# A change to a kernel

A Trainium2 kernel in Tile. Each change is traced through the code before it is run; then its result is given, and at the end why.

## The inputs

From the reference program:

~~~python
D_MODEL = 1024
BATCH = 1
SEQ = 1024
DEPTH = 1
N_HEADS = 8
HEAD_DIM = 64
N_KV = 2
GROUP = N_HEADS // N_KV
ROT_DIM = HEAD_DIM // 4
ROPE_THETA = 500000.0
CMP_BLOCK = 32
CMP_STRIDE = 16
CMP_HIDDEN = 4 * HEAD_DIM
SEL_BLOCK = 64
SEL_TOPK = 16
WINDOW = 512
Q_BLOCK = 128
N_NSA_BRANCHES = 3
ATTN_WIDTH = N_HEADS * HEAD_DIM
KV_WIDTH = N_KV * HEAD_DIM
POOL_WIDTH = 512
POOL_WINDOWS = (2, 4, 8, 16)
POOL_GROUP = POOL_WIDTH // len(POOL_WINDOWS)
D_FF = 4 * D_MODEL
IN_SIZES = (ATTN_WIDTH, 6 * KV_WIDTH, N_NSA_BRANCHES * N_HEADS, POOL_WIDTH, 2 * D_MODEL)
IN_WIDTH = sum(IN_SIZES)
EPS = 1e-6
NEG_INF = -1e30
FORCE_SCORE = 1e4
kernel_name = "nsa_pool_gated_hybrid_block"
_drawn_inputs = setup_inputs
def setup_inputs(seed: int = 0) -> dict:
    key = jax.random.key(seed)
    ks = jax.random.split(key, 20)
    f32 = jnp.float32
    def nrm(k, shape, fan_in):
        return jax.random.normal(k, shape, f32) * (fan_in ** -0.5)
    def gain(k, shape):
        return 1.0 + 0.05 * jax.random.normal(k, shape, f32)
    L = DEPTH
    return {
        "x": jax.random.normal(ks[0], (BATCH, SEQ, D_MODEL), f32),
        "norm_mix": gain(ks[1], (L, D_MODEL)),
        "w_in": nrm(ks[2], (L, D_MODEL, IN_WIDTH), D_MODEL),
        "cmp_pe_k": 0.02 * jax.random.normal(ks[3], (L, CMP_BLOCK, HEAD_DIM), f32),
        "cmp_pe_v": 0.02 * jax.random.normal(ks[4], (L, CMP_BLOCK, HEAD_DIM), f32),
        "cmp_k_w1": nrm(ks[5], (L, CMP_BLOCK * HEAD_DIM, CMP_HIDDEN), CMP_BLOCK * HEAD_DIM),
        "cmp_k_w2": nrm(ks[6], (L, CMP_HIDDEN, HEAD_DIM), CMP_HIDDEN),
        "cmp_v_w1": nrm(ks[7], (L, CMP_BLOCK * HEAD_DIM, CMP_HIDDEN), CMP_BLOCK * HEAD_DIM),
        "cmp_v_w2": nrm(ks[8], (L, CMP_HIDDEN, HEAD_DIM), CMP_HIDDEN),
        "w_branch_attn": nrm(ks[9], (L, ATTN_WIDTH, D_MODEL), ATTN_WIDTH),
        "pool_w": nrm(ks[10], (L, len(POOL_WINDOWS), POOL_GROUP, POOL_GROUP), POOL_GROUP),
        "pool_scale": 1.0 + 0.1 * jax.random.normal(ks[11], (L, POOL_WIDTH), f32),
        "w_branch_pool": nrm(ks[12], (L, POOL_WIDTH, D_MODEL), POOL_WIDTH),
        "w_out": nrm(ks[13], (L, D_MODEL, D_MODEL), D_MODEL),
        "norm_mlp": gain(ks[14], (L, D_MODEL)),
        "w_ff1": nrm(ks[15], (L, D_MODEL, D_FF), D_MODEL),
        "w_ff2": nrm(ks[16], (L, D_FF, D_MODEL), D_FF),
        "norm_final": gain(ks[17], (D_MODEL,)),
    }
def setup_inputs(seed=0):
    import zlib
    import numpy as np
    out = dict(_drawn_inputs(seed))
    spreads = {}
    factors = {'cmp_pe_k': 200.0, 'cmp_pe_v': 8.0}
    for name, (base, spread) in spreads.items():
        noise = np.random.default_rng([zlib.crc32(name.encode()), seed]).standard_normal(out[name].shape)
        drawn = base * np.exp(spread * noise) if base else spread * noise
        out[name] = __import__('jax').numpy.asarray(drawn.astype(out[name].dtype))
    for name, factor in factors.items():
        out[name] = (out[name] * factor).astype(out[name].dtype)
    return out
~~~

## The kernel

This version passes the check below.

~~~python
from contextlib import ExitStack
import numpy as np
import concourse.bass as bass
import concourse.tile as tile
from concourse import mybir
F32 = mybir.dt.float32
F32R = mybir.dt.float32r
BF16 = mybir.dt.bfloat16
AF = mybir.ActivationFunctionType
ALU = mybir.AluOpType
AX = mybir.AxisListType
PSUM = bass.MemoryType.PSUM
DRAM = bass.MemoryType.DRAM
P = 128
S = 1024
D = 1024
NT = S // P
NK = D // P
HALF = 512
NH = 8
DH = 64
NG = 2
NCB = 64
WT = 4
FF = 4096
EPS = 1e-6
NEG = -1e30
C_Q, C_KC, C_VS, C_KW, C_GATE, C_POOL, C_GA, C_GB = 0, 512, 896, 1024, 1280, 1304, 1816, 2840
def build(tc, a, out, dbg=None):
    nc = tc.nc
    dbg = dbg or {}
    SUB, ADD, MUL, MAX = ALU.subtract, ALU.add, ALU.mult, ALU.max
    def f(ap):
        return ap.bitcast(F32)
    def dump(name, ap):
        if name in dbg:
            nc.sync.dma_start(dbg[name], ap)
    root = ExitStack()
    def pool(stack, name, bufs=1, space=None, side=None):
        kw = dict(name=name, bufs=bufs, reuse_waits="tile")
        if space is DRAM:
            kw.pop("reuse_waits")
        if space is not None:
            kw["space"] = space
        if side is not None:
            kw["side"] = side
        return stack.enter_context(tc.tile_pool(**kw))
    def mm3(ps, terms, first=True, last=True):
        n = len(terms)
        for i, (sh, sl, mh, ml) in enumerate(terms):
            nc.tensor.matmul(ps, lhsT=sh, rhs=mh, start=first and i == 0, stop=False)
            nc.tensor.matmul(ps, lhsT=sh, rhs=ml, start=False, stop=False)
            nc.tensor.matmul(ps, lhsT=sl, rhs=mh, start=False, stop=last and i == n - 1)
    def sub(eng, lo, src, hi):
        eng.tensor_tensor(lo, src, f(hi), op=SUB)
    cp = pool(root, "const")
    xgp = pool(root, "xg")
    dram = pool(root, "dram", space=DRAM)
    gmix = cp.tile([P, NK], F32, name="gmix")
    nc.sync.dma_start(gmix, a["norm_mix"])
    XH = [xgp.tile([P, S], F32R, tag=f"xh{k}", name=f"xh{k}") for k in range(NK)]
    XL = [xgp.tile([P, S], F32R, tag=f"xl{k}", name=f"xl{k}") for k in range(NK)]
    ident = cp.tile([P, P], F32, name="ident")
    identb = cp.tile([P, P], BF16, name="identb")
    maskb = cp.tile([P, 2, P], BF16, name="maskb")
    cmpmask = cp.tile([P, NT, NCB], BF16, name="cmpmask")
    cosT = cp.tile([P, NT, 8], F32, name="cosT")
    sinT = cp.tile([P, NT, 8], F32, name="sinT")
    cosC = cp.tile([P, 8], F32, name="cosC")
    sinC = cp.tile([P, 8], F32, name="sinC")
    invcnt = cp.tile([P, 4, 16], F32, name="invcnt")
    vcol = cp.tile([P, 1], F32, name="vcol")
    peT = cp.tile([P, 2, 16], F32, name="peT")
    pscale = cp.tile([P, 4], F32, name="pscale")
    gmlp = cp.tile([P, NK], F32, name="gmlp")
    gfin = cp.tile([P, NK], F32, name="gfin")
    ones = cp.tile([P, P], F32, name="ones")
    ss = cp.tile([P, NT], F32, name="ss")
    rcol = cp.tile([P, NT], F32, name="rcol")
    rhalf = cp.tile([P, NT], F32, name="rhalf")
    req = cp.tile([P, NT], F32, name="req")
    sg = cp.tile([P, NT, 24], F32, name="sg")
    rB = cp.tile([P, S], F32, name="rB")
    def rsqrt(y, src, wk, n):
        ms = wk.tile([P, NT], F32, name="rs_ms", bufs=2)[:, :n]
        sq = wk.tile([P, NT], F32, name="rs_sq", bufs=2)[:, :n]
        y0 = wk.tile([P, NT], F32, name="rs_y", bufs=2)[:, :n]
        t0 = wk.tile([P, NT], F32, name="rs_t", bufs=2)[:, :n]
        nc.vector.tensor_scalar(ms, src, 1.0 / D, EPS, op0=MUL, op1=ADD)
        nc.scalar.activation(sq, ms, AF.Sqrt)
        nc.vector.reciprocal(y0, sq)
        nc.vector.tensor_tensor(t0, y0, y0, op=MUL)
        nc.vector.tensor_tensor(t0, t0, ms, op=MUL)
        nc.vector.tensor_scalar(t0, t0, -0.5, 1.5, op0=MUL, op1=ADD)
        nc.vector.tensor_tensor(y, y0, t0, op=MUL)
    def bcast(dst, col, ps, wk):
        for j in range(4):
            dg = wk.tile([P, P], F32, name="diag", bufs=1)
            nc.vector.tensor_scalar(dg, ident, col[:, j:j + 1], None, op0=MUL)
            nc.tensor.matmul(ps[:, j * P:(j + 1) * P], lhsT=ones, rhs=dg, start=True, stop=True)
        nc.scalar.copy(dst, ps)
    def rope(eng, v, nh, cos, sin, wk):
        cb = cos[:, None, None, :].to_broadcast([P, nh, 2, 8])
        sb = sin[:, None, :].to_broadcast([P, nh, 8])
        A = wk.tile([P, 8, 2, 8], F32, name="ropeA", bufs=2)[:, :nh]
        B = wk.tile([P, 8, 2, 8], F32, name="ropeB", bufs=2)[:, :nh]
        x = v[:, :, 0:16].rearrange("p h (b e) -> p h b e", b=2)
        eng.tensor_tensor(A, x, cb, op=MUL)
        eng.tensor_tensor(B[:, :, 0], x[:, :, 1], sb, op=MUL)
        eng.tensor_tensor(B[:, :, 1], x[:, :, 0], sb, op=MUL)
        eng.tensor_tensor(x[:, :, 0], A[:, :, 0], B[:, :, 0], op=SUB)
        eng.tensor_tensor(x[:, :, 1], A[:, :, 1], B[:, :, 1], op=ADD)
    def cols(w, c0, n, k0=0, nk=NK):
        return w[k0 * P:(k0 + nk) * P, c0:c0 + n].rearrange("(k p) c -> p k c", p=P)
    strm = pool(root, "strm")
    def load(src, lo_eng=None, blk=None):
        _, na, n = src.shape
        raw = strm.tile([P, 1024], F32, tag="wraw", name="wraw", bufs=2)
        if blk is None:
            hi = strm.tile([P, 1024], F32R, tag="whi", name="whi", bufs=2)
            lo = strm.tile([P, 1024], F32R, tag="wlo", name="wlo", bufs=2)
        else:
            hi = blk.tile([P, 560], F32R, tag="bhi", name="bhi", bufs=5)
            lo = blk.tile([P, 560], F32R, tag="blo", name="blo", bufs=5)
        v, h, l = raw[:, :na * n], hi[:, :na * n], lo[:, :na * n]
        nc.sync.dma_start(v.rearrange("p (a n) -> p a n", a=na), src)
        nc.scalar.copy(h, v)
        sub(lo_eng or nc.gpsimd, l, v, h)
        return h.rearrange("p (a n) -> p a n", a=na), l.rearrange("p (a n) -> p a n", a=na)
    attn = ExitStack()
    vk = pool(attn, "vk")
    vst = [vk.tile([P, NT, NG, P], F32R, name=f"vst{b}") for b in range(2)]
    vch = vk.tile([DH, NG, P], F32R, name="vch")
    kds = vk.tile([P, NG, NCB + S], F32R, name="kds")
    kdw = vk.tile([P, NG, S], F32R, name="kdw")
    qd = [dram.tile([P, 2 * NH * DH], F32, name=f"qd{t}") for t in range(NT)]
    gbd = [[dram.tile([P, HALF], F32, name=f"gbd{m}_{h}") for h in range(2)] for m in range(NK)]
    tad = [[dram.tile([P, HALF], F32, name=f"tad{m}_{h}") for h in range(2)] for m in range(NK)]
    kvctx = ExitStack()
    kvp = pool(kvctx, "kv", side="right")
    kvA = kvp.tile([P, NT, 512], F32, name="kvA")
    blkctx = ExitStack()
    blk = pool(blkctx, "blk")
    with ExitStack() as st:
        pa = pool(st, "pa")
        ps0 = pool(st, "ps0", bufs=8, space=PSUM)
        acc = [ps0.tile([P, HALF], F32, name="acc0") for _ in range(NT)]
        for k in range(NK):
            xr = pa.tile([P, S], F32, name="xr", bufs=3)
            wr = pa.tile([P, HALF], F32, name="wr", bufs=2)
            wh = pa.tile([P, HALF], F32R, name="wh", bufs=3)
            wl = pa.tile([P, HALF], F32R, name="wl", bufs=3)
            nc.sync.dma_start(wr, a["w_in"][k * P:(k + 1) * P, C_KC:C_KC + HALF])
            nc.sync.dma_start(xr, a["xT"][k * P:(k + 1) * P, :])
            nc.scalar.copy(wh, wr)
            sub(nc.gpsimd, wl, wr, wh)
            for h in range(2):
                sl = slice(h * HALF, (h + 1) * HALF)
                nc.vector.tensor_scalar(XH[k][:, sl], xr[:, sl], gmix[:, k:k + 1], None, op0=MUL)
                nc.vector.scalar_tensor_tensor(XL[k][:, sl], xr[:, sl], gmix[:, k:k + 1], f(XH[k][:, sl]),
                                               op0=MUL, op1=SUB)
            for t in range(NT):
                sl = slice(t * P, (t + 1) * P)
                mm3(acc[t], [(XH[k][:, sl], XL[k][:, sl], wh, wl)], first=k == 0, last=k == NK - 1)
            if k == 0:
                for t_, n_ in ((ident, "ident"), (identb, "identb"), (maskb, "maskb"), (cmpmask, "cmpmask"),
                               (cosT, "cosT"), (sinT, "sinT"), (cosC, "cosC"), (sinC, "sinC"),
                               (invcnt, "invcnt"), (vcol, "vcol"), (peT, "peT"), (pscale, "pool_scale"),
                               (gmlp, "norm_mlp"), (gfin, "norm_final")):
                    nc.sync.dma_start(t_, a[n_])
                nc.gpsimd.memset(ones, 1.0)
            xt = pa.tile([P, D], F32, name="xt", bufs=2)
            nc.sync.dma_start(xt, a["x"][k * P:(k + 1) * P, :])
            nc.scalar.activation(xt, xt, AF.Square, accum_out=ss[:, k:k + 1])
        rsqrt(rcol, ss, pa, NT)
        nc.vector.tensor_scalar(rhalf, rcol, 0.5, None, op0=MUL)
        nc.vector.tensor_scalar(req, rcol, 0.125, None, op0=MUL)
        for t in range(NT):
            rc = rcol[:, t:t + 1]
            nc.scalar.activation(kvA[:, t, 0:384], acc[t][:, 0:384], AF.Copy, scale=rc)
            vv = acc[t][:, 384:512].rearrange("p (g d) -> p g d", g=NG)
            nc.vector.tensor_scalar(vst[0][:, t, :, 0:DH], vv, rc, None, op0=MUL)
            nc.vector.scalar_tensor_tensor(vst[0][:, t, :, DH:P], vv, rc, f(vst[0][:, t, :, 0:DH]),
                                           op0=MUL, op1=SUB)
    psTctx = ExitStack()
    psT = pool(psTctx, "psT", bufs=2, space=PSUM)
    def dup(ap):
        n = ap.shape[1]
        return ap[:, :, None, :].to_broadcast([P, n, 2, DH])
    with ExitStack() as st:
        psF = pool(st, "psF", bufs=4, space=PSUM)
        psH = pool(st, "psH", bufs=2, space=PSUM)
        wkA = pool(st, "wkA", side="right")
        def compress(kv):
            X = wkA.tile([P, 16, NG, NCB], F32, name="X")
            Xh = wkA.tile([P, 16, NG, NCB], F32R, name="Xh")
            Xl = wkA.tile([P, 16, NG, NCB], F32R, name="Xl")
            nc.gpsimd.memset(X[DH:P, :, :, NCB - 1:NCB], 0.0)
            for t4 in range(NT // 4):
                ps = psT.tile([P, HALF], F32, name="psT")
                for j in range(4):
                    nc.tensor.transpose(ps[:, j * P:(j + 1) * P], kvA[:, 4 * t4 + j, kv * P:(kv + 1) * P], ident)
                for jj in range(2):
                    rows = slice(jj * DH, (jj + 1) * DH)
                    c0 = 32 * t4 - jj
                    lo = 1 if c0 < 0 else 0
                    for g in range(NG):
                        src = ps[g * DH:(g + 1) * DH].rearrange("p (b l) -> p l b", l=16)[:, :, lo:]
                        dst = X[rows, :, g, c0 + lo:c0 + 32]
                        pe = peT[rows, kv][:, :, None].to_broadcast([DH, 16, 32 - lo])
                        nc.vector.tensor_tensor(dst, src, pe, op=ADD)
            hid = psH.tile([P, HALF], F32, name="psH")[:, :256]
            w1 = a["cmp_k_w1" if kv == 0 else "cmp_v_w1"]
            for c in range(4):
                cs = slice(4 * c, 4 * c + 4)
                nc.scalar.copy(Xh[:, cs], X[:, cs])
                sub(nc.vector, Xl[:, cs], X[:, cs], Xh[:, cs])
                wh, wl = load(w1[:, cs, :], nc.vector if c % 2 else nc.gpsimd)
                mm3(hid, [(Xh[:, 4 * c + l].rearrange("p g b -> p (g b)"),
                           Xl[:, 4 * c + l].rearrange("p g b -> p (g b)"), wh[:, l], wl[:, l])
                          for l in range(4)], first=c == 0, last=c == 3)
            w2 = wkA.tile([P, 2, DH], F32, name="w2", bufs=1)
            w2h = wkA.tile([P, 2, DH], F32R, name="w2h", bufs=1)
            w2l = wkA.tile([P, 2, DH], F32R, name="w2l", bufs=1)
            nc.sync.dma_start(w2, cols(a["cmp_k_w2" if kv == 0 else "cmp_v_w2"], 0, DH, 0, 2))
            nc.scalar.copy(w2h, w2)
            sub(nc.gpsimd, w2l, w2, w2h)
            g1 = wkA.tile([P, 256], F32, name="g1", bufs=1)
            g2 = wkA.tile([P, 256], F32, name="g2", bufs=1)
            nc.scalar.activation(g1, hid, AF.Square)
            nc.vector.tensor_scalar(g1, g1, 0.044715, 1.0, op0=MUL, op1=ADD)
            nc.vector.tensor_tensor(g1, g1, hid, op=MUL)
            nc.scalar.activation(g2, g1, AF.Tanh, scale=0.7978845608028654)
            nc.vector.scalar_tensor_tensor(g1, g2, 1.0, hid, op0=ADD, op1=MUL)
            hps = psH.tile([P, HALF], F32, name="psH")[:, :256].rearrange("p (c r) -> p c r", c=2)
            for c in range(2):
                nc.tensor.transpose(hps[:, c], g1[:, c * P:(c + 1) * P], ident)
            hh = wkA.tile([P, 2, P], F32R, name="hh", bufs=1)
            hl = wkA.tile([P, 2, P], F32R, name="hl", bufs=1)
            nc.scalar.copy(hh, hps)
            nc.vector.tensor_tensor(hl, hps, f(hh), op=SUB)
            cps = psH.tile([P, HALF], F32, name="psH")[:, :DH]
            mm3(cps, [(hh[:, c], hl[:, c], w2h[:, c], w2l[:, c]) for c in range(2)])
            if kv == 0:
                kc = wkA.tile([P, 2, DH], F32, name="kc", bufs=1)
                for e in range(2):
                    nc.scalar.activation(kc[:, e], cps, AF.Copy, scale=0.5)
                rope(nc.vector, kc, 2, cosC, sinC, wkA)
                dump("kcmp", kc[:, 0])
                tp = psH.tile([P, HALF], F32, name="psH")[:, :P]
                nc.tensor.transpose(tp, kc.rearrange("p e d -> p (e d)"), ident)
                tp = tp.rearrange("p (g b) -> p g b", g=NG)
                kh = kds[:, :, 0:NCB]
                nc.scalar.copy(kh, tp)
                nc.vector.tensor_tensor(kh[DH:P], tp[DH:P], f(kh[DH:P]), op=SUB)
            else:
                vc = wkA.tile([P, DH], F32, name="vc", bufs=1)
                vh = wkA.tile([P, P], F32R, name="vh", bufs=1)
                nc.scalar.activation(vc, cps, AF.Copy, scale=0.5)
                dump("vcmp", vc)
                nc.scalar.copy(vh[:, 0:DH], vc)
                sub(nc.vector, vh[:, DH:P], vc, vh[:, 0:DH])
                for g in range(NG):
                    nc.vector.tensor_copy(vch[:, g], f(vh[g * DH:(g + 1) * DH]))
        def keys(t, br, dst):
            c0 = 256 + 128 * br
            ps = psT.tile([P, HALF], F32, name="psT")[:, :P]
            rope(nc.vector, kvA[:, t, c0:c0 + 128].rearrange("p (h d) -> p h d", d=DH), NG, cosT[:, t], sinT[:, t], wkA)
            nc.tensor.transpose(ps, kvA[:, t, c0:c0 + P], ident)
            for g in range(NG):
                src = ps[g * DH:(g + 1) * DH]
                nc.scalar.copy(dst[0:DH, g], src)
                nc.vector.tensor_tensor(dst[DH:P, g], src, f(dst[0:DH, g]), op=SUB)
        def block_w(c0, n):
            return [load(cols(a["w_in"], c0, n, 2 * c, 2), nc.vector, blk) for c in range(4)]
        def block2(w):
            for t in range(NT):
                sl = slice(t * P, (t + 1) * P)
                ps = psF.tile([P, HALF], F32, name="psF")
                mm3(ps[:, :280], [(XH[k][:, sl], XL[k][:, sl], w[k // 2][0][:, k % 2], w[k // 2][1][:, k % 2])
                                  for k in range(NK)])
                rc = rcol[:, t:t + 1]
                nc.scalar.activation(kvA[:, t, 384:512], ps[:, 0:128], AF.Copy, scale=rc)
                vv = ps[:, 128:256].rearrange("p (g d) -> p g d", g=NG)
                nc.vector.tensor_scalar(vst[1][:, t, :, 0:DH], vv, rc, None, op0=MUL)
                nc.vector.scalar_tensor_tensor(vst[1][:, t, :, DH:P], vv, rc, f(vst[1][:, t, :, 0:DH]),
                                               op0=MUL, op1=SUB)
                nc.scalar.activation(sg[:, t], ps[:, 256:280], AF.Tanh, scale=rhalf[:, t:t + 1])
                keys(t, 1, kdw[:, :, t * P:(t + 1) * P])
            nc.vector.tensor_scalar(sg, sg, 0.5, 0.5, op0=MUL, op1=ADD)
        def qblock(b):
            w = block_w(b * 256, 256)
            for t in range(NT):
                sl = slice(t * P, (t + 1) * P)
                ps = psF.tile([P, HALF], F32, name="psF")
                mm3(ps[:, :256], [(XH[k][:, sl], XL[k][:, sl], w[k // 2][0][:, k % 2], w[k // 2][1][:, k % 2])
                                  for k in range(NK)])
                q = wkA.tile([P, 4, 2, DH], F32, name="q", bufs=2)
                nc.scalar.activation(q, dup(ps[:, :256].rearrange("p (h d) -> p h d", d=DH)), AF.Copy,
                                     scale=req[:, t:t + 1])
                rope(nc.gpsimd, q.rearrange("p h e d -> p (h e) d"), 8, cosT[:, t], sinT[:, t], wkA)
                nc.sync.dma_start(qd[t][:, b * 512:(b + 1) * 512], q.rearrange("p h e d -> p (h e d)"))
                if b == 0:
                    keys(t, 0, kds[:, :, NCB + t * P:NCB + (t + 1) * P])
                elif t in (2, 5):
                    hf = t // 3
                    bcast(rB[:, hf * HALF:(hf + 1) * HALF], rcol[:, 4 * hf:4 * hf + 4],
                          psH.tile([P, HALF], F32, name="psH"), wkA)
        w2b = block_w(C_KW, 280)
        compress(0)
        compress(1)
        block2(w2b)
        qblock(0)
        qblock(1)
        dump("kds", f(kds))
        dump("kdw", f(kdw))
        dump("vst0", f(vst[0]))
        dump("vst1", f(vst[1]))
        dump("sg", sg)
        dump("rB", rB)
    kvctx.close()
    blkctx.close()
    with ExitStack() as st:
        psF = pool(st, "psF2", bufs=4, space=PSUM)
        wb = pool(st, "wb")
        mxh = wb.tile([P, 4, S], F32R, name="mxh")
        mxl = wb.tile([P, 4, S], F32R, name="mxl")
        pwh = wb.tile([P, 4, P], F32R, name="pwh")
        pwl = wb.tile([P, 4, P], F32R, name="pwl")
        with ExitStack() as st2:
            wu = pool(st2, "wu")
            PADS = 16
            pwr = wu.tile([P, PADS + S], F32, name="s", bufs=3)[:, :4 * P].rearrange("p (g d) -> p g d", g=4)
            nc.sync.dma_start(pwr, a["pool_w"].rearrange("g c d -> c g d"))
            nc.scalar.copy(pwh, pwr)
            sub(nc.gpsimd, pwl, pwr, pwh)
            def pool_in(m):
                wh, wl = load(cols(a["w_in"], C_POOL + m * P, P))
                u = wu.tile([P, PADS + S], F32, name="u", bufs=2)
                nc.gpsimd.memset(u[:, :PADS], 0.0)
                for hf in range(2):
                    sl = slice(hf * HALF, (hf + 1) * HALF)
                    ps = psF.tile([P, HALF], F32, name="psF")
                    mm3(ps, [(wh[:, k], wl[:, k], XH[k][:, sl], XL[k][:, sl]) for k in range(NK)])
                    nc.vector.tensor_tensor(u[:, PADS + hf * HALF:PADS + (hf + 1) * HALF], ps, rB[:, sl], op=MUL)
                w = 2 << m
                cur, sh = u, 1
                while sh < w:
                    nxt = wu.tile([P, PADS + S], F32, name="s", bufs=3)
                    b0 = 2 * sh if 2 * sh < PADS else PADS
                    nc.vector.tensor_tensor(nxt[:, b0:], cur[:, b0:], cur[:, b0 - sh:PADS + S - sh], op=ADD)
                    cur, sh = nxt, 2 * sh
                pl = wu.tile([P, PADS + S], F32, name="s", bufs=3)[:, :S]
                p16 = wu.tile([P, 16], F32, name="p16", bufs=1)
                nc.vector.scalar_tensor_tensor(pl[:, 16:], cur[:, PADS + 16:], 1.0 / w, u[:, PADS + 16:],
                                               op0=MUL, op1=SUB)
                nc.vector.tensor_tensor(p16, cur[:, PADS:PADS + 16], invcnt[:, m], op=MUL)
                nc.vector.tensor_tensor(pl[:, :16], p16, u[:, PADS:PADS + 16], op=SUB)
                plh = wu.tile([P, S], F32R, name="plh", bufs=1)
                pll = wu.tile([P, S], F32R, name="pll", bufs=1)
                nc.scalar.copy(plh, pl)
                sub(nc.vector, pll, pl, plh)
                return m, plh, pll
            def pool_mix(m, plh, pll):
                for hf in range(2):
                    sl = slice(hf * HALF, (hf + 1) * HALF)
                    ps = psF.tile([P, HALF], F32, name="psF")
                    mm3(ps, [(pwh[:, m], pwl[:, m], plh[:, sl], pll[:, sl])])
                    nc.scalar.activation(mxh[:, m, sl], ps, AF.Copy, scale=pscale[:, m:m + 1])
                    nc.vector.scalar_tensor_tensor(mxl[:, m, sl], ps, pscale[:, m:m + 1], f(mxh[:, m, sl]),
                                                   op0=MUL, op1=SUB)
            wg = pool(st2, "wg", side="right")
            prev = None
            for m in (3, 2, 1, 0):
                cur = pool_in(m)
                if prev is not None:
                    pool_mix(*prev)
                prev = cur
            for m in range(NK):
                gh, gl = load(cols(a["w_in"], C_GB + m * P, P))
                bh, bl = load(cols(a["w_branch_pool"], m * P, P, 0, 4))
                zz = []
                for hf in range(2):
                    sl = slice(hf * HALF, (hf + 1) * HALF)
                    ps = psF.tile([P, HALF], F32, name="psF")
                    mm3(ps, [(gh[:, k], gl[:, k], XH[k][:, sl], XL[k][:, sl]) for k in range(NK)])
                    z = wg.tile([P, HALF], F32, name="z", bufs=3)
                    nc.vector.tensor_tensor(z, ps, rB[:, sl], op=MUL)
                    nc.scalar.activation(z, z, AF.Tanh, scale=0.5)
                    zz.append(z)
                if m == 0:
                    pool_mix(*prev)
                for hf in range(2):
                    sl = slice(hf * HALF, (hf + 1) * HALF)
                    ps = psF.tile([P, HALF], F32, name="psF")
                    mm3(ps, [(bh[:, k], bl[:, k], mxh[:, k, sl], mxl[:, k, sl]) for k in range(4)])
                    gb = wg.tile([P, HALF], F32, name="gb", bufs=2)
                    nc.vector.scalar_tensor_tensor(gb, zz[hf], 1.0, ps, op0=ADD, op1=MUL)
                    nc.sync.dma_start(gbd[m][hf], gb)
    octx = ExitStack()
    op = pool(octx, "o", side="right")
    oT = op.tile([P, 4, S], F32, name="oT")
    with ExitStack() as st:
        wk = pool(st, "wkB")
        psS = pool(st, "psS", bufs=2, space=PSUM)
        psO = pool(st, "psO", bufs=1, space=PSUM)
        oacc = psO.tile([P, 2, 2, P], F32, name="oacc")
        psG = pool(st, "psG", bufs=1, space=PSUM)
        def ga_terms():
            for m in range(NK):
                gh, gl = load(cols(a["w_in"], C_GA + m * P, P))
                for hf in range(2):
                    sl = slice(hf * HALF, (hf + 1) * HALF)
                    ps = psG.tile([P, HALF], F32, name="psG")
                    for k in range(NK):
                        mm3(ps, [(gh[:, k], gl[:, k], XH[k][:, sl], XL[k][:, sl])], k == 0, k == NK - 1)
                        if k < NK - 1:
                            yield
                    z = wk.tile([P, HALF], F32, name="z", bufs=2)
                    nc.vector.tensor_tensor(z, ps, rB[:, sl], op=MUL)
                    nc.scalar.activation(z, z, AF.Tanh, scale=0.5)
                    nc.sync.dma_start(tad[m][hf], z)
                    yield
        def load_q(i, g):
            qi = wk.tile([P, HALF], F32, name="qi", bufs=2)
            nc.sync.dma_start(qi, qd[i][:, g * HALF:(g + 1) * HALF])
            return qi
        def split_q(qi):
            ps = psT.tile([P, HALF], F32, name="psT").rearrange("p (h n) -> p h n", h=4)
            for h in range(4):
                nc.tensor.transpose(ps[:, h], qi[:, h * P:(h + 1) * P], ident)
            qh = wk.tile([P, 4, P], F32R, name="qh", bufs=2)
            ql = wk.tile([P, 4, P], F32R, name="ql", bufs=2)
            nc.scalar.copy(qh, ps)
            nc.vector.tensor_tensor(ql, ps, f(qh), op=SUB)
            return qh, ql
        def scores(ps, q, kd, masks):
            nc.tensor.matmul(ps, lhsT=q[0], rhs=kd, start=True, stop=False)
            nc.tensor.matmul(ps, lhsT=q[1], rhs=kd, start=False, stop=not masks)
            for n, (c, w, m) in enumerate(masks):
                nc.tensor.matmul(ps[:, c:c + w], lhsT=identb, rhs=m, start=False, stop=n == len(masks) - 1)
        diag, far = maskb[:, 0], maskb[:, 1]
        def softmax_part(u, e, j, v, p):
            nm, sm = u["nm"][:, e, j:j + 1], u["sm"][:, e, j:j + 1]
            flat = len(v.shape) == 2
            nc.vector.tensor_reduce(nm, v, axis=AX.X if flat else AX.XY, op=MAX, negate=True)
            nc.scalar.activation(p if flat else p.rearrange("p (a n) -> p a n", a=2), v, AF.Exp, bias=nm, accum_out=sm)
        def unit_sel(u, e):
            i, g = u["i"], u["g"]
            ns = (i + 1) * P
            ks, cm, q = kds[:, g, :], cmpmask[:, i], u["q"][e]
            s = psS.tile([P, 2, HALF], F32, name="psS")
            pS = wk.tile([P, NCB + S], F32, name="pS", bufs=4)
            u["pS"].append(pS)
            hs = ns // 2
            if i == NT - 1:
                scores(s[:, 0, :], q, ks[:, NCB:NCB + hs], [])
                scores(s[:, 1, :], q, ks[:, NCB + hs:NCB + ns], [(hs - P, P, diag)])
                sv = s
            elif NCB + ns <= HALF:
                scores(s[:, 0, :NCB + ns], q, ks[:, :NCB + ns], [(0, NCB, cm), (NCB + ns - P, P, diag)])
                sv = s[:, 0, NCB:NCB + ns]
            else:
                scores(s[:, 0, :NCB + hs], q, ks[:, :NCB + hs], [(0, NCB, cm)])
                scores(s[:, 1, NCB:NCB + hs], q, ks[:, NCB + hs:NCB + ns], [(hs - P, P, diag)])
                sv = s[:, :, NCB:NCB + hs]
            softmax_part(u, e, 1, sv, pS[:, NCB:NCB + ns])
            if i < NT - 1:
                softmax_part(u, e, 0, s[:, 0, 0:NCB], pS[:, :NCB])
        def unit_win(u, e):
            i, g = u["i"], u["g"]
            nw = u["nw"]
            kw, q = kdw[:, g, u["w0"] * P:(i + 1) * P], u["q"][e]
            w = psS.tile([P, 2, HALF], F32, name="psS")
            pW = wk.tile([P, 5 * P], F32, name="pW", bufs=4)
            u["pW"].append(pW)
            hw = nw // 2
            if nw < HALF:
                wv = w[:, 0, :nw]
                scores(wv, q, kw, [(nw - P, P, diag)])
            else:
                scores(w[:, 0, :hw], q, kw[:, :hw], [(0, P, far)] if i >= WT else [])
                if i == NT - 1:
                    scores(w[:, 0, HALF - NCB:], q, kds[:, g, 0:NCB], [(0, NCB, cmpmask[:, i])])
                scores(w[:, 1, :hw], q, kw[:, hw:], [(hw - P, P, diag)])
                wv = w[:, :, :hw]
            softmax_part(u, e, 2, wv, pW[:, :nw])
            if i == NT - 1:
                softmax_part(u, e, 0, w[:, 0, HALF - NCB:], u["pS"][e][:, :NCB])
            if e == 1:
                ns = (i + 1) * P
                h0 = 2 * u["hp"]
                c = u["cc"]
                nc.vector.tensor_scalar(c, u["sm"], 1e-30, None, op0=MAX)
                nc.vector.reciprocal(c, c)
                nc.vector.tensor_tensor(c, c, sg[:, i].rearrange("p (b h) -> p h b", b=3)[:, h0:h0 + 2], op=MUL)
                if i == 0:
                    nc.vector.tensor_scalar(c[:, :, 0], c[:, :, 0], vcol, None, op0=MUL)
                for e_ in range(2):
                    pS, pW = u["pS"][e_], u["pW"][e_]
                    nc.vector.tensor_scalar(pS[:, NCB:NCB + ns], pS[:, NCB:NCB + ns], c[:, e_, 1:2], None, op0=MUL)
                    nc.vector.tensor_scalar(pS[:, :NCB], pS[:, :NCB], c[:, e_, 0:1], None, op0=MUL)
                    nc.gpsimd.tensor_tensor(pW[:, :nw], pW[:, :nw], c[:, e_, 2:3].to_broadcast([P, nw]), op=MUL)
        def units_a(i, hp, q):
            w0 = max(0, i - WT)
            u = dict(i=i, hp=hp, g=hp // 2, w0=w0, nw=(i + 1 - w0) * P, pS=[], pW=[],
                     q=[(q[0][:, 2 * (hp % 2) + e], q[1][:, 2 * (hp % 2) + e]) for e in range(2)])
            for n in ("nm", "sm", "cc"):
                u[n] = wk.tile([P, 2, 3], F32, name=n, bufs=3)
            return u, [lambda e=e, fn=fn: fn(u, e) for e in range(2) for fn in (unit_sel, unit_win)]
        ngrp = [0]
        def units_b(u):
            i, hp, g, nw, w0 = (u[n] for n in ("i", "hp", "g", "nw", "w0"))
            blocks = [(u["pS"], NCB + b * P, vst[0][:, b, g], P) for b in range(i + 1)]
            blocks += [(u["pW"], b * P, vst[1][:, w0 + b, g], P) for b in range(nw // P)]
            blocks.append((u["pS"], 0, vch[:, g], NCB))
            o = oacc[:, hp % 2]
            nb = len(blocks)
            groups = [blocks[b0:b0 + 2] for b0 in range(0, nb, 2)]
            parts = {}
            def tr(gi):
                bl = groups[gi]
                n = len(bl)
                ps = psT.tile([P, HALF], F32, name="psT").rearrange("p (b e n) -> p b e n", b=2, e=2)
                for j, (src, c0, _, _) in enumerate(bl):
                    for e in range(2):
                        nc.tensor.transpose(ps[:, j, e], src[e][:, c0:c0 + P], ident)
                ph = wk.tile([P, 2, 2, P], F32R, name="ph", bufs=3)
                pl = wk.tile([P, 2, 2, P], F32R, name="pl", bufs=3)
                nc.scalar.copy(ph[:, :n], ps[:, :n])
                ngrp[0] += 1
                nc.vector.tensor_tensor(pl[:, :n], ps[:, :n], f(ph[:, :n]), op=SUB)
                parts[gi] = (ph, pl)
            def pv(gi):
                ph, pl = parts.pop(gi)
                for j, (_, _, v, rows) in enumerate(groups[gi]):
                    b = 2 * gi + j
                    nc.tensor.matmul(o, lhsT=v, rhs=ph[:rows, j], start=b == 0, stop=False)
                    nc.tensor.matmul(o, lhsT=v, rhs=pl[:rows, j], start=False, stop=b == nb - 1)
                if gi == len(groups) - 1:
                    ot = wk.tile([P, 2, P], F32, name="ot", bufs=2)
                    nc.scalar.copy(ot[DH:P], o[DH:P])
                    for e in range(2):
                        nc.vector.tensor_tensor(oT[e * DH:(e + 1) * DH, hp, i * P:(i + 1) * P], o[0:DH, e],
                                                ot[DH:P, e], op=ADD)
            seq = []
            for gi in range(len(groups)):
                seq.append(lambda gi=gi: tr(gi))
                if gi >= LAG:
                    seq.append(lambda gi=gi: pv(gi - LAG))
            for gi in range(max(0, len(groups) - LAG), len(groups)):
                seq.append(lambda gi=gi: pv(gi))
            return seq
        LAG = 1
        fill = ga_terms()
        pairs = [(i, hp) for i in range(NT) for hp in range(NH // 2)]
        weight = [min(i + 1, 5) + i + 2 for i, _ in pairs]
        total, nterm = sum(weight), 2 * NK * NK
        done, given = 0.0, 0
        def advance(w):
            nonlocal done, given
            done += w
            while given < nterm and given < nterm * done / total:
                next(fill, None)
                given += 1
        qi = load_q(0, 0)
        q = split_q(qi)
        qnext = load_q(0, 1)
        bseq, bw = [], 0
        for n in range(len(pairs) + 1):
            aseq = []
            if n < len(pairs):
                i, hp = pairs[n]
                u, aseq = units_a(i, hp, q)
                if hp % 2:
                    def nxt(j=2 * i + hp // 2 + 1):
                        nonlocal q, qnext
                        if j < 2 * NT:
                            q = split_q(qnext)
                            if j + 1 < 2 * NT:
                                qnext = load_q((j + 1) // 2, (j + 1) % 2)
                    aseq.append(nxt)
            na, nb = len(aseq), len(bseq)
            tot = na + nb
            ia = 0
            for ib in range(nb + 1):
                want = na if ib == nb else (ib * na) // nb + 1 if nb else na
                while ia < min(want, na):
                    aseq[ia]()
                    advance(bw / tot)
                    ia += 1
                if ib < nb:
                    bseq[ib]()
                    advance(bw / tot)
            if n < len(pairs):
                bseq, bw = units_b(u), weight[n]
        for _ in fill:
            pass
        dump("oT", oT)
    psTctx.close()
    attn.close()
    accp = pool(root, "acc")
    acc = accp.tile([P, NK, S], F32, name="accx")
    r2B = accp.tile([P, S], F32, name="r2B")
    HH = [xgp.tile([P, S], F32R, tag=f"xh{k}", name=f"hh{k}") for k in range(NK)]
    HL = [xgp.tile([P, S], F32R, tag=f"xl{k}", name=f"hl{k}") for k in range(NK)]
    def sumsq_r(sqa, wk, psp, dst, hf):
        ps = psp.tile([P, HALF], F32, name="psm")
        for j in range(4):
            nc.tensor.matmul(ps[:, 2 * j:2 * j + 1], lhsT=sqa[:, j * P:(j + 1) * P], rhs=ones[:, 0:1],
                             start=True, stop=True)
        col = wk.tile([P, NT], F32, name="rs_c", bufs=2)[:, :4]
        rsqrt(col, ps[:, 0:8:2], wk, 4)
        ps2 = psp.tile([P, HALF], F32, name="psm")
        bcast(dst, col, ps2, wk)
    def square_into(sqa, src, m, wk):
        if m == 0:
            nc.scalar.activation(sqa, src, AF.Square)
        else:
            sq = wk.tile([P, HALF], F32, name="sq", bufs=1)
            nc.scalar.activation(sq, src, AF.Square)
            nc.gpsimd.tensor_tensor(sqa, sqa, sq, op=ADD)
    psM = pool(root, "psM", bufs=4, space=PSUM)
    psY = pool(root, "psY", bufs=4, space=PSUM)
    with ExitStack() as st:
        wm = pool(st, "wm")
        for hf in range(2):
            sl = slice(hf * HALF, (hf + 1) * HALF)
            oh = wm.tile([P, 4, HALF], F32R, name="oh")
            ol = wm.tile([P, 4, HALF], F32R, name="ol")
            for c in range(4):
                nc.scalar.copy(oh[:, c], oT[:, c, sl])
                sub(nc.vector, ol[:, c], oT[:, c, sl], oh[:, c])
            mg = []
            for m in range(NK):
                wh, wl = load(cols(a["w_branch_attn"], m * P, P, 0, 4))
                ps = psM.tile([P, HALF], F32, name="psm")
                mm3(ps, [(wh[:, k], wl[:, k], oh[:, k], ol[:, k]) for k in range(4)])
                ta = wm.tile([P, HALF], F32, name="ta", bufs=2)
                gb = wm.tile([P, HALF], F32, name="gb", bufs=1)
                nc.sync.dma_start(acc[:, m, sl], a["xT"][m * P:(m + 1) * P, sl])
                nc.sync.dma_start(ta, tad[m][hf])
                nc.sync.dma_start(gb, gbd[m][hf])
                nc.vector.scalar_tensor_tensor(ta, ta, 1.0, ps, op0=ADD, op1=MUL)
                nc.vector.tensor_tensor(ta, ta, gb, op=ADD)
                mh = wm.tile([P, HALF], F32R, name=f"mh{m}")
                ml = wm.tile([P, HALF], F32R, name=f"ml{m}")
                nc.scalar.copy(mh, ta)
                sub(nc.vector, ml, ta, mh)
                mg.append((mh, ml))
            sqa = wm.tile([P, HALF], F32, name="sqa", bufs=1)
            for m in range(NK):
                wh, wl = load(cols(a["w_out"], m * P, P))
                ps = psM.tile([P, HALF], F32, name="psm")
                mm3(ps, [(wh[:, k], wl[:, k], mg[k][0], mg[k][1]) for k in range(NK)])
                nc.vector.scalar_tensor_tensor(acc[:, m, sl], ps, 0.5, acc[:, m, sl], op0=MUL, op1=ADD)
                nc.vector.tensor_scalar(HH[m][:, sl], acc[:, m, sl], gmlp[:, m:m + 1], None, op0=MUL)
                nc.vector.scalar_tensor_tensor(HL[m][:, sl], acc[:, m, sl], gmlp[:, m:m + 1], f(HH[m][:, sl]),
                                               op0=MUL, op1=SUB)
                square_into(sqa, acc[:, m, sl], m, wm)
            sumsq_r(sqa, wm, psM, r2B[:, sl], hf)
        dump("x2", acc)
        dump("r2B", r2B)
    octx.close()
    with ExitStack() as st:
        wf = pool(st, "wf")
        def load_rows(src, q):
            raw = strm.tile([P, 1024], F32, tag="wraw", name="wraw", bufs=2)
            hi = wf.tile([P, 1024], F32R, name=f"w2h{q}")
            lo = wf.tile([P, 1024], F32R, name=f"w2l{q}")
            nc.sync.dma_start(raw, src)
            nc.scalar.copy(hi, raw)
            sub(nc.gpsimd, lo, raw, hi)
            return hi, lo
        NGRP = FF // P // 4
        for j in range(NGRP):
            fh, fl = [], []
            for q in range(4):
                ht = 4 * j + q
                wh, wl = load(cols(a["w_ff1"], ht * P, P))
                fhq = wf.tile([P, S], F32R, name=f"fh{q}")
                flq = wf.tile([P, S], F32R, name=f"fl{q}")
                for hf in range(2):
                    sl = slice(hf * HALF, (hf + 1) * HALF)
                    ps = psY.tile([P, HALF], F32, name="psy")
                    mm3(ps, [(wh[:, k], wl[:, k], HH[k][:, sl], HL[k][:, sl]) for k in range(NK)])
                    t0 = wf.tile([P, HALF], F32, name="t0", bufs=2)
                    nc.vector.scalar_tensor_tensor(t0, ps, 0.0, r2B[:, sl], op0=MAX, op1=MUL)
                    nc.scalar.activation(t0, t0, AF.Square)
                    nc.scalar.copy(fhq[:, sl], t0)
                    sub(nc.vector, flq[:, sl], t0, fhq[:, sl])
                fh.append(fhq)
                fl.append(flq)
            w2 = [load_rows(a["w_ff2"][(4 * j + q) * P:(4 * j + q + 1) * P, :], q) for q in range(4)]
            lastg = j == NGRP - 1
            for hf in range(2):
                sl = slice(hf * HALF, (hf + 1) * HALF)
                if lastg:
                    sqa = wf.tile([P, HALF], F32, name="sqa", bufs=1)
                for m in range(NK):
                    ms = slice(m * P, (m + 1) * P)
                    ps = psM.tile([P, HALF], F32, name="psm")
                    mm3(ps, [(w2[q][0][:, ms], w2[q][1][:, ms], fh[q][:, sl], fl[q][:, sl]) for q in range(4)])
                    nc.vector.tensor_tensor(acc[:, m, sl], ps, acc[:, m, sl], op=ADD)
                    if lastg:
                        square_into(sqa, acc[:, m, sl], m, wf)
                if lastg:
                    sumsq_r(sqa, wf, psM, r2B[:, sl], hf)
                    for m in range(NK):
                        ot = wf.tile([P, HALF], F32, name="t0", bufs=2)
                        nc.vector.scalar_tensor_tensor(ot, acc[:, m, sl], gfin[:, m:m + 1], r2B[:, sl],
                                                       op0=MUL, op1=MUL)
                        nc.sync.dma_start(out[m * P:(m + 1) * P, sl], ot)
    root.close()
def layouts(inputs):
    import ml_dtypes
    g = {k: np.asarray(v) for k, v in inputs.items()}
    c = np.ascontiguousarray
    x = g["x"][0]
    col = lambda v: c(v.reshape(-1, P).T)
    w1 = lambda v: c(v[0].reshape(2, 16, DH, 256).transpose(0, 2, 1, 3).reshape(P, 16, 256))
    pe = [g[n][0].reshape(2, 16, DH).transpose(0, 2, 1).reshape(P, 16) for n in ("cmp_pe_k", "cmp_pe_v")]
    ar = {
        "x": c(x), "xT": c(x.T), "norm_mix": col(g["norm_mix"][0]), "norm_mlp": col(g["norm_mlp"][0]),
        "norm_final": col(g["norm_final"]), "pool_scale": col(g["pool_scale"][0]), "w_in": c(g["w_in"][0]),
        "cmp_k_w1": w1(g["cmp_k_w1"]), "cmp_v_w1": w1(g["cmp_v_w1"]), "cmp_k_w2": c(g["cmp_k_w2"][0]),
        "cmp_v_w2": c(g["cmp_v_w2"][0]), "peT": c(np.stack(pe, 1)), "pool_w": c(g["pool_w"][0]),
        "w_branch_attn": c(g["w_branch_attn"][0]), "w_branch_pool": c(g["w_branch_pool"][0]),
        "w_out": c(g["w_out"][0]), "w_ff1": c(g["w_ff1"][0]), "w_ff2": c(g["w_ff2"][0]),
    }
    f4, bf = np.float32, ml_dtypes.bfloat16
    n = np.arange(P)
    inv = (500000.0 ** (-np.arange(0, 16, 2, dtype=np.float64) / 16)).astype(f4)
    ang = np.arange(S, dtype=f4)[:, None] * inv
    angc = (np.arange(NCB, dtype=f4) * 16 + 31)[:, None] * inv
    tok = lambda v: c(v.reshape(NT, P, 8).transpose(1, 0, 2))
    ar["cosT"], ar["sinT"] = tok(np.cos(ang)), tok(np.sin(ang))
    ar["cosC"], ar["sinC"] = c(np.tile(np.cos(angc), (2, 1))), c(np.tile(np.sin(angc), (2, 1)))
    ar["ident"] = np.eye(P, dtype=f4)
    ar["identb"] = np.eye(P, dtype=f4).astype(bf)
    k, q = n[None, :], n[:, None]
    ar["maskb"] = c(np.stack([np.where(k > q, NEG, 0.0), np.where(k <= q, NEG, 0.0)], 1).astype(bf))
    t = np.arange(NT)[None, :, None] * P + n[:, None, None]
    ar["cmpmask"] = np.where(16 * np.arange(NCB)[None, None, :] + 31 > t, NEG, 0.0).astype(bf)
    cnt = np.stack([1.0 / np.minimum(np.arange(16) + 1, w) for w in (2, 4, 8, 16)]).astype(f4)
    ar["invcnt"] = c(np.broadcast_to(cnt, (P, 4, 16)))
    ar["vcol"] = (n >= 31).astype(f4)[:, None]
    return ar
def kernel(**inputs):
    import concourse.bacc as bacc
    from concourse.bass_utils import run_bass_kernel_spmd
    nc = bacc.Bacc("TRN2", target_bir_lowering=False, num_devices=1)
    arrays, aps = {}, {}
    for name, v in layouts(inputs).items():
        arrays[f"in_{name}"] = v
        aps[name] = nc.dram_tensor(f"in_{name}", v.shape, mybir.dt.from_np(v.dtype), kind="ExternalInput").ap()
    out = nc.dram_tensor("outT", (D, S), F32, kind="ExternalOutput").ap()
    with tile.TileContext(nc) as tc:
        build(tc, aps, out)
    r = run_bass_kernel_spmd(nc, [arrays], core_ids=[0])
    return np.ascontiguousarray(r.results[0]["outT"].T)[None]
~~~

## The check

Each version is built for the chip and then run in the instruction-level simulator with its race detector on. The run must end, and the outputs must be finite and agree with the reference within bounds. A version can fail by a data race, a semaphore race, a deadlock, NaN or inf, wrong values, a read of memory that it has not written, or a refusal by the build. The simulator fills memory that was never written with NaN and refuses most reads of bytes that still belong to an earlier tile. Tile gives a tile its slot at its first write; tiles of one tag take their slots in the order in which the code first writes them, while other ready work may be reordered; a deadlock over slots is found when the kernel is built. The race detector takes semaphore waits and drains, with what follows from them, as order. Queue order serves between TensorE's matmuls and transposes, except in the row-tile case below; on another engine it does not order a compute instruction's write after an earlier compute instruction's read, whatever the distance. It also counts as data races, when nothing orders them, two engines on one PSUM bank and 32-partition quadrant, reads included; two matmuls from different row tiles of one tiling mode into one bank and quadrant; and two Pool instructions in which different Q7 cores both read or both write the same 16 partitions, the cores being counted from each operand's start partition. A wait on an engine's compute instruction covers its earlier compute instructions. Most reads of SBUF or PSUM bytes last written under another tensor's name are refused, padding included.

## Change 1, to the kernel above

~~~diff
--- before.py
+++ after.py
@@ -94,11 +94,13 @@
         nc.vector.tensor_scalar(t0, t0, -0.5, 1.5, op0=MUL, op1=ADD)
         nc.vector.tensor_tensor(y, y0, t0, op=MUL)
     def bcast(dst, col, ps, wk):
-        for j in range(4):
-            dg = wk.tile([P, P], F32, name="diag", bufs=1)
-            nc.vector.tensor_scalar(dg, ident, col[:, j:j + 1], None, op0=MUL)
-            nc.tensor.matmul(ps[:, j * P:(j + 1) * P], lhsT=ones, rhs=dg, start=True, stop=True)
-        nc.scalar.copy(dst, ps)
+        n = col.shape[1]
+        dg = wk.tile([P, HALF], F32, name="sq", bufs=1)
+        for j in range(n):
+            js = slice(j * P, (j + 1) * P)
+            nc.vector.tensor_scalar(dg[:, js], ident, col[:, j:j + 1], None, op0=MUL)
+            nc.tensor.matmul(ps[:, js], lhsT=ones, rhs=dg[:, js], start=True, stop=True)
+        nc.scalar.copy(dst, ps[:, :n * P])
     def rope(eng, v, nh, cos, sin, wk):
         cb = cos[:, None, None, :].to_broadcast([P, nh, 2, 8])
         sb = sin[:, None, :].to_broadcast([P, nh, 8])
@@ -601,27 +603,35 @@
     attn.close()
     accp = pool(root, "acc")
     acc = accp.tile([P, NK, S], F32, name="accx")
-    r2B = accp.tile([P, S], F32, name="r2B")
+    r2B = rB
     HH = [xgp.tile([P, S], F32R, tag=f"xh{k}", name=f"hh{k}") for k in range(NK)]
     HL = [xgp.tile([P, S], F32R, tag=f"xl{k}", name=f"hl{k}") for k in range(NK)]
-    def sumsq_r(sqa, wk, psp, dst, hf):
-        ps = psp.tile([P, HALF], F32, name="psm")
-        for j in range(4):
-            nc.tensor.matmul(ps[:, 2 * j:2 * j + 1], lhsT=sqa[:, j * P:(j + 1) * P], rhs=ones[:, 0:1],
-                             start=True, stop=True)
-        col = wk.tile([P, NT], F32, name="rs_c", bufs=2)[:, :4]
-        rsqrt(col, ps[:, 0:8:2], wk, 4)
-        ps2 = psp.tile([P, HALF], F32, name="psm")
+    def sumsq_r(sqs, wk, psp, dst):
+        ps = psp.tile([P, HALF], F32, name=PSN[id(psp)])
+        n = sqs[0].shape[1] // P
+        for j in range(n):
+            for e, sq in enumerate(sqs):
+                nc.tensor.matmul(ps[:, 2 * j:2 * j + 1], lhsT=sq[:, j * P:(j + 1) * P], rhs=ones[:, 0:1],
+                                 start=e == 0, stop=e == len(sqs) - 1)
+        col = wk.tile([P, NT], F32, name="rs_c", bufs=2)[:, :n]
+        rsqrt(col, ps[:, 0:2 * n:2], wk, n)
+        ps2 = psp.tile([P, HALF], F32, name=PSN[id(psp)])
         bcast(dst, col, ps2, wk)
-    def square_into(sqa, src, m, wk):
+    def square_into(sqs, src, m, wk, sqa):
+        n = src.shape[1]
         if m == 0:
-            nc.scalar.activation(sqa, src, AF.Square)
+            nc.scalar.activation(sqa[:, :n], src, AF.Square)
+            sqs.append(sqa[:, :n])
         else:
-            sq = wk.tile([P, HALF], F32, name="sq", bufs=1)
+            sq = wk.tile([P, HALF], F32, name="sq", bufs=1)[:, :n]
             nc.scalar.activation(sq, src, AF.Square)
-            nc.gpsimd.tensor_tensor(sqa, sqa, sq, op=ADD)
+            if m == NK - 1:
+                sqs.append(sq)
+            else:
+                nc.gpsimd.tensor_tensor(sqa[:, :n], sqa[:, :n], sq, op=ADD)
     psM = pool(root, "psM", bufs=4, space=PSUM)
     psY = pool(root, "psY", bufs=4, space=PSUM)
+    PSN = {id(psM): "psm", id(psY): "psy"}
     with ExitStack() as st:
         wm = pool(st, "wm")
         for hf in range(2):
@@ -633,12 +643,11 @@
                 sub(nc.vector, ol[:, c], oT[:, c, sl], oh[:, c])
             mg = []
             for m in range(NK):
-                wh, wl = load(cols(a["w_branch_attn"], m * P, P, 0, 4))
+                wh, wl = load(cols(a["w_branch_attn"], m * P, P, 0, 4), nc.vector if m % 2 else nc.gpsimd)
                 ps = psM.tile([P, HALF], F32, name="psm")
                 mm3(ps, [(wh[:, k], wl[:, k], oh[:, k], ol[:, k]) for k in range(4)])
                 ta = wm.tile([P, HALF], F32, name="ta", bufs=2)
                 gb = wm.tile([P, HALF], F32, name="gb", bufs=1)
-                nc.sync.dma_start(acc[:, m, sl], a["xT"][m * P:(m + 1) * P, sl])
                 nc.sync.dma_start(ta, tad[m][hf])
                 nc.sync.dma_start(gb, gbd[m][hf])
                 nc.vector.scalar_tensor_tensor(ta, ta, 1.0, ps, op0=ADD, op1=MUL)
@@ -648,19 +657,21 @@
                 nc.scalar.copy(mh, ta)
                 sub(nc.vector, ml, ta, mh)
                 mg.append((mh, ml))
-            sqa = wm.tile([P, HALF], F32, name="sqa", bufs=1)
+            if hf == 1:
+                sumsq_r(sqs, wm, psY, r2B[:, :HALF])
+            sqa = accp.tile([P, HALF], F32, name="sqa", bufs=1)
+            sqs = []
             for m in range(NK):
-                wh, wl = load(cols(a["w_out"], m * P, P))
+                wh, wl = load(cols(a["w_out"], m * P, P), nc.vector if m % 2 else nc.gpsimd)
+                nc.sync.dma_start(acc[:, m, sl], a["xT"][m * P:(m + 1) * P, sl])
                 ps = psM.tile([P, HALF], F32, name="psm")
                 mm3(ps, [(wh[:, k], wl[:, k], mg[k][0], mg[k][1]) for k in range(NK)])
                 nc.vector.scalar_tensor_tensor(acc[:, m, sl], ps, 0.5, acc[:, m, sl], op0=MUL, op1=ADD)
                 nc.vector.tensor_scalar(HH[m][:, sl], acc[:, m, sl], gmlp[:, m:m + 1], None, op0=MUL)
                 nc.vector.scalar_tensor_tensor(HL[m][:, sl], acc[:, m, sl], gmlp[:, m:m + 1], f(HH[m][:, sl]),
                                                op0=MUL, op1=SUB)
-                square_into(sqa, acc[:, m, sl], m, wm)
-            sumsq_r(sqa, wm, psM, r2B[:, sl], hf)
+                square_into(sqs, acc[:, m, sl], m, accp, sqa)
         dump("x2", acc)
-        dump("r2B", r2B)
     octx.close()
     with ExitStack() as st:
         wf = pool(st, "wf")
@@ -672,6 +683,12 @@
             nc.scalar.copy(hi, raw)
             sub(nc.gpsimd, lo, raw, hi)
             return hi, lo
+        def finish(sl, sqs):
+            sumsq_r(sqs, accp, psY, r2B[:, sl])
+            for m in range(NK):
+                nc.vector.scalar_tensor_tensor(acc[:, m, sl], acc[:, m, sl], gfin[:, m:m + 1], r2B[:, sl],
+                                               op0=MUL, op1=MUL)
+                nc.sync.dma_start(out[m * P:(m + 1) * P, sl], acc[:, m, sl])
         NGRP = FF // P // 4
         for j in range(NGRP):
             fh, fl = [], []
@@ -684,6 +701,8 @@
                     sl = slice(hf * HALF, (hf + 1) * HALF)
                     ps = psY.tile([P, HALF], F32, name="psy")
                     mm3(ps, [(wh[:, k], wl[:, k], HH[k][:, sl], HL[k][:, sl]) for k in range(NK)])
+                    if ht == 0 and hf == 0:
+                        sumsq_r(sqs, accp, psM, r2B[:, HALF:])
                     t0 = wf.tile([P, HALF], F32, name="t0", bufs=2)
                     nc.vector.scalar_tensor_tensor(t0, ps, 0.0, r2B[:, sl], op0=MAX, op1=MUL)
                     nc.scalar.activation(t0, t0, AF.Square)
@@ -692,25 +711,23 @@
                 fh.append(fhq)
                 fl.append(flq)
             w2 = [load_rows(a["w_ff2"][(4 * j + q) * P:(4 * j + q + 1) * P, :], q) for q in range(4)]
-            lastg = j == NGRP - 1
-            for hf in range(2):
-                sl = slice(hf * HALF, (hf + 1) * HALF)
-                if lastg:
-                    sqa = wf.tile([P, HALF], F32, name="sqa", bufs=1)
+            last = j == NGRP - 1
+            segs = [(0, 512), (512, 256), (768, 256)] if last else [(0, 512), (512, 512)]
+            pend = None
+            for c0, n in segs:
+                sl = slice(c0, c0 + n)
+                sqs = []
                 for m in range(NK):
                     ms = slice(m * P, (m + 1) * P)
-                    ps = psM.tile([P, HALF], F32, name="psm")
+                    ps = psM.tile([P, HALF], F32, name="psm")[:, :n]
                     mm3(ps, [(w2[q][0][:, ms], w2[q][1][:, ms], fh[q][:, sl], fl[q][:, sl]) for q in range(4)])
                     nc.vector.tensor_tensor(acc[:, m, sl], ps, acc[:, m, sl], op=ADD)
-                    if lastg:
-                        square_into(sqa, acc[:, m, sl], m, wf)
-                if lastg:
-                    sumsq_r(sqa, wf, psM, r2B[:, sl], hf)
-                    for m in range(NK):
-                        ot = wf.tile([P, HALF], F32, name="t0", bufs=2)
-                        nc.vector.scalar_tensor_tensor(ot, acc[:, m, sl], gfin[:, m:m + 1], r2B[:, sl],
-                                                       op0=MUL, op1=MUL)
-                        nc.sync.dma_start(out[m * P:(m + 1) * P, sl], ot)
+                    if last:
+                        square_into(sqs, acc[:, m, sl], m, accp, sqa)
+                    if pend and m == 1:
+                        finish(*pend)
+                pend = (sl, sqs) if last else None
+        finish(*pend)
     root.close()
 def layouts(inputs):
     import ml_dtypes
~~~

### Trace

1. The hunks in order.
   - `bcast`: the 512 B `diag` tile becomes one `[P, HALF]` tile named `sq`, bufs=1, in `wk`; n comes from `col.shape[1]`.
   - `r2B = rB`: a separate 4 KiB tile goes away.
   - `sumsq_r` takes a list `sqs`, accumulates over its members, and picks the PSUM tag through `PSN`.
   - `square_into` takes `sqs` and `sqa`; at m=7 the `sq` tile is kept in the list instead of being added.
   - The split of some weights alternates between Vector and Pool.
   - The `xT` load into `acc` moves to the `w_out` loop.
   - `sqa` moves to `accp`; the sum for half 0 is postponed into hf=1, on `psY`.
   - `dump("r2B", ...)` is removed.
   - `finish` is new and writes the result in `acc`, then stores it.
   - Half 1 of the first norm is done at `ht == 0 and hf == 0`, on `psM`.
   - The last group has three segments, with `finish` called at m==1 of the following one.

2. Space in the `wkA` phase is tight, so bytes per partition are added up. const 8,928; xg 65,536; strm 24,576; vk 16,384+1,024+8,704+8,192 = 34,304; kvA 16,384; blk 10×2,240 = 22,400. wkA: X, Xh, Xl 24,576; w2 trio 1,536; g1, g2 2,048; hh, hl 2,048; kc 512; vc 256; vh 512; q 4,096; rope 2,048; `sq` 2,048, together 39,680. The total is 211,808 against about 208 KiB (the usable size the SBUF page of the Trainium skill gives). It fits with about 1,000 bytes over.

3. Space in the `wm` phase. Removed: r2B 4,096, wm's sqa 2,048 and diag 512. Added: sqa and sq in `accp` (wm's old sq is matched by the new dg there) 4,096, plus rs tags of some 320 bytes, which move in part only. Net, the phase shrinks by about 2 KiB. The FFN phase has no oT and is far from the limit.

4. `bcast` from `qblock`: col has 4 columns, js runs 0:128 to 384:512, and all of `dg` read by each matmul is written by the Vector line before it. `ps[:, :512]` goes to rB. Ranges are right. Operands are F32 throughout as before; PSUM is read by ScalarE only.

5. Does reusing rB as r2B lose live data? rB's last readers are the `ga_terms` multiplies, all traced before `for _ in fill` ends. r2B's first write follows in hf=1 of `wm`. The overwrite is a WAR on one tile, which Tile tracks. Values are safe.

6. First postponed sum. In hf=0: m=0 writes sqa and appends it; m=1..6 allocate `sq` in `accp` and add it; m=7 writes `sq` and appends it. At hf=1, `sumsq_r(sqs, wm, psY, ...)` runs before the new `sqa` tile is made and before any new `sq` of `accp`; its dg lies in `wm`. Per column 2j, start is on e=0 and stop on e=1. Does start for column 2 harm column 0? It clears bits of the bank and not data, and column 0 has already had both its matmuls. The sum is complete: m=0..6 in sqa, m=7 in sq.

7. Second postponed sum at ht=0, hf=0. The first FFN matmul group fills a psY tile; `sumsq_r` takes two psM tiles of four. Its matmuls read sqa and the m=7 `sq`; then `bcast` makes a new `sq` in `accp` as dg. That write waits for the release of the old `sq`, whose last readers are these matmuls, traced earlier and not dependent on dg. No cycle. r2B[:, 512:] is written before hf=1 reads it; r2B[:, :512] was written in step 6.

8. The moved `xT` DMA writes acc[:, m, sl] before the `scalar_tensor_tensor` that reads it. Every m and half is covered.

9. Last group, j=7. Segment 0, columns 0:512: `pend` is None. m=0 writes sqa[:, :512]; m=1..6 add; m=7 allocates one `sq`, call it A, and appends it. `pend = (0:512, [sqa[:, :512], A])`. `sqs` is a new list per segment, but `sqa` is not a new tile: no `accp.tile` for it stands in this loop, so it is still the tile of hf=1.

10. Segment 1, columns 512:768, n=256. m=0: `nc.scalar.activation(sqa[:, :n], src, AF.Square)` overwrites sqa[:, :256]. Has segment 0's sum been read by then? No: `finish(*pend)` comes only at m==1. So columns 0:256 of segment 0's partial sum are lost, replaced by squares of tokens 512:768. That alone gives wrong norms.

11. m=1 of segment 1, in trace order. `square_into` comes first: `sq = wk.tile(... name="sq", bufs=1)`, call it B, is written by an ACT Square; then Pool adds B into sqa[:, :256]. Only afterwards does `finish` trace its matmuls, which read sqa[:, 0:128] and A[:, 0:128], and so on.

12. Can B get its slot? The tag has one slot, held by A. A's release depends on all its accessors, and the last of them are the e=1 matmuls of `finish`. Could the scheduler hoist those ahead of B's Square, since other ready work may move? The e=0 matmul for j=0 reads sqa[:, 0:128], last written by the Pool add, so it waits for that add. The add reads B, so it waits for B's Square. The Square waits for A's release. A's e=1 matmul for j=0 accumulates into the same `ps[:, 0:1]` as e=0 and comes after it. The loop closes: Square(B) → add → matmul e=0 → matmul e=1 reading A → release of A → Square(B). No reorder breaks it.

13. Does a second slot exist by another route? `wk` is `accp` in both calls, the name is `sq` in both and bufs=1. `[:, :n]` only slices after allocation. No. The condition `if pend and m == 1` does hold, as pend is a non-empty tuple. Segment 2 would repeat the same pattern.

14. Other places. `finish` writes acc in place and stores it afterwards; later segments touch other columns, so no conflict. PSUM tags psY for `finish` use two of four slots, with no FFN tile pending. `PSN` is defined before any call.

15. Weighing. Two faults stand: the overwritten sqa (wrong values) and the slot cycle over `sq`. The cycle is certain on every schedule and is met when the kernel is built, before any value is computed. No space or operand refusal was found ahead of it. The forecast is a deadlock over the single `sq` slot at m=1 of the second segment in the last FFN group.

Verdict before the run: it deadlocks (chance of passing: 3 in 100).

### Result

The version deadlocked.

~~~text
DeadlockException: Deadlock detected!
Tile sq_12892 (needed by I-12893, InstActivation from kernel.py::627) is waiting for a slot of tag 'sq' (without tag= or offset=, a tile's tag is its name) of pool 'acc' (bufs=1); all of that tag's slots are held by sq_12861.
If the tiles on a line above must be live at the same time, raise bufs= for their tag or give some of them another tag.
  line 775, in kernel: with tile.TileContext(nc) as tc:
~~~

## Trying a fix

Steps 11 and 12 found it: sq_12891's place in the trace is B's, here printed as sq_12892, needed by I-12893, the Square of `square_into`; sq_12861 is A. Calling `finish` before m=0's `square_into` frees A and also cures step 10's overwrite, without another slot.

~~~diff
--- before.py
+++ after.py
@@ -723,8 +723,8 @@
                     mm3(ps, [(w2[q][0][:, ms], w2[q][1][:, ms], fh[q][:, sl], fl[q][:, sl]) for q in range(4)])
                     nc.vector.tensor_tensor(acc[:, m, sl], ps, acc[:, m, sl], op=ADD)
+                    if pend and m == 0:
+                        finish(*pend)
                     if last:
                         square_into(sqs, acc[:, m, sl], m, accp, sqa)
-                    if pend and m == 1:
-                        finish(*pend)
                 pend = (sl, sqs) if last else None
         finish(*pend)
~~~

The sums' matmuls now read `sqa` and A before either is reused; `dg` waits only for them, and B only for `dg`. Each sum still follows the next segment's first matmul group. No byte is added, which matters: the `wm` phase comes to about 210,272 of about 212,800 bytes, so second slots for both tags would not fit. The remaining risk is a fault the deadlock hid, such as a read or race in the narrow segments; none was found. Chance of passing: 88 in 100.

The patched version passed the check.

The patched version passed the check (not run on a chip), which confirms that calling `finish` first removes the cycle. It cures the fault; a sum that has a next segment is now traced after one matmul group of that segment instead of two. The `sqa` half was not run alone. "sq_12891's place in the trace is B's" names a tile that no message holds; B is `sq_12892`. "Each sum still follows the next segment's first matmul group" is false for the last segment, which has no next.

## Why change 1 failed

The rule comes from `bufs=1` and the message: a tile holds the slot until its last reader, so that reader must not wait on what the slot's next tile produces. A buffer reused without a new tile needs its pending reads issued before the next write. Before the change both held: `sumsq_r` came before the next half's squares, and `sq` was last read by its own add.

On a chip. The build stops while the instructions are being ordered, so no program exists and nothing reaches a chip.

The trace in hindsight. The forecast was right. Step 12 decided it, on the tiles that steps 9 and 11 name.

Step 3 is false in "is far from the limit". The FFN phase takes 8,928 + 65,536 + 24,576 + 37,184 (`accp`) + 69,632 (`wf`) = 205,856, which is about 7,000 bytes under about 212,800.

The second fault, step 10's overwritten `sqa`, is real in the printed code, but no run shows it: the build stopped before any value existed. The patched version reads the old sums first and so mends both together. Whether a new `sqa` alone would break the cycle was not run.

To carry over. When reads are postponed past later writes, list each tile that they still need and count the slots of its tag. Check that the reads do not wait on what a tile waiting for one of those slots produces, and that no buffer they need is rewritten in the code before them.
